# A change to a kernel

A Trainium2 kernel in raw Bass. Each change is traced through the code before it is run; then its result is given, and at the end why.

## The inputs

From the reference program:

~~~python
D_MODEL = 1024
BATCH = 1
SEQ = 1024
DEPTH = 1
HEAD_DIM = 64
ATTN_HEADS = 8
ATTN_W = ATTN_HEADS * HEAD_DIM
CONV_W = 256
MEM_HEADS = 4
MEM_W = MEM_HEADS * HEAD_DIM
MIX_W = ATTN_W + CONV_W + MEM_W
N_MEM = 256
DILATED_PATTERNS = ((128, 1), (512, 4), (2048, 16))
ROPE_THETA = 500000.0
ROT_DIM = HEAD_DIM // 4
CONV_K = 31
FFN_CONV_K = 3
D_FF = 2816
IN_COLS = 3 * ATTN_W + 2 * CONV_W + MEM_W
SPLITS = (ATTN_W, 2 * ATTN_W, 3 * ATTN_W, 3 * ATTN_W + 2 * CONV_W)
NORM_EPS = 1e-6
NEG_INF = -1e30
GRID_W = 64
CTX_LEN = 256
ROPE_THETA_2 = 10000.0
F32 = jnp.float32
A_HEADS = 4
A_QK = HEAD_DIM
A_V = 2 * HEAD_DIM
A_QBLOCK = 128
B_HEADS = 4
B_DK = HEAD_DIM // 2
B_DV = HEAD_DIM
B_GATE_RANK = 16
B_GATE_TAU = 16.0
B_CHUNK = 64
C_HEADS = 4
C_DH = HEAD_DIM
NA_ROWS = 8
NA_COLS = 16
A_WIDTH = A_HEADS * A_V
B_WIDTH = B_HEADS * B_DV
C_WIDTH = C_HEADS * C_DH
MIX_WIDTH = A_WIDTH + B_WIDTH + C_WIDTH
IN_WIDTH = sum(IN_SIZES)
N_GROUPS = 4
EXPERTS_PER_GROUP = 8
TOP_K = 2
def setup_inputs(seed=0):
    out = dict(first_inputs(seed))
    for name, value in second_inputs(seed + 1).items():
        if name != "x":
            out[name + "_2"] = value
    return out
def setup_inputs(seed=0):
    import zlib
    import numpy as np
    out = dict(_drawn_inputs(seed))
    spreads = {}
    factors = {'mix_norm_g': 5.757,
     'mem_norm_g': 8.0,
     'q_norm_g': 8.0,
     'k_norm_g': 8.0,
     'mq_norm_g': 8.0,
     'mk_norm_g': 8.0,
     'conv_dw_b': 4.134,
     'conv_ln_g': 5.199,
     'conv_ln_b': 6.263,
     'ffn_norm_g': 3.53,
     'ffn_dw_b': 3.458,
     'b_mod_2': 2.802,
     'norm1_g_2': 8.0,
     'norm2_g_2': 5.651,
     'diff_lambda_2': 4.728,
     'diff_sub_g_2': 43.133,
     'gla_w_decay_2': 3.892,
     'gla_b_decay_2': 8.0,
     'gla_norm_g_2': 8.0,
     'na_rel_bias_2': 64.0,
     'b_router_group_2': 8.0,
     'b_router_expert_2': 27.761,
     'final_g_2': 8.823}
    for name, (base, spread) in spreads.items():
        noise = np.random.default_rng([zlib.crc32(name.encode()), seed]).standard_normal(out[name].shape)
        drawn = base * np.exp(spread * noise) if base else spread * noise
        out[name] = jnp.asarray(drawn.astype(out[name].dtype))
    for name, factor in factors.items():
        out[name] = (out[name] * factor).astype(out[name].dtype)
    return out
~~~

## The kernel

This version passes the check below. Parts that the changes do not touch are left out, as marked.

~~~python
from contextlib import ExitStack
import numpy as np
import concourse.bass as bass
from concourse import mybir
F32 = mybir.dt.float32
I32 = mybir.dt.int32
U32 = mybir.dt.uint32
U8 = mybir.dt.uint8
ACT = mybir.ActivationFunctionType
ALU = mybir.AluOpType
AX = mybir.AxisListType
P = 128
T = 1024
D = 1024
KD = D // P
NMEM = 256
NCTX = 256
FF = 2816
KF = FF // P
BANK = 512
EPS = 1e-6
NEG = -1e30
SCALE = 64.0 ** -0.5
class Phase:
# ... lines 25 to 32 left out
    def sb(self, name, shape, dt=F32):
        return self.ctx.enter_context(self.nc.sbuf_tensor(f"{self.tag}_{name}", shape, dt))
    def ps(self, name, shape, dt=F32):
        return self.ctx.enter_context(self.nc.psum_tensor(f"{self.tag}_{name}", shape, dt))
    def sem(self, name):
        self.sems.append(self.nc.alloc_semaphore(f"{self.tag}_{name}"))
        return self.sems[-1]
class Steps:
    def __init__(self, eng, sem):
        self.eng, self.sem, self.n, self.i, self.k = eng, sem, 0, None, 0
# ... lines 43 to 47 left out
    def done(self, ins):
        ins.then_inc(self.sem, 1)
        if self.i is None:
            self.n += 1
            self.eng.wait_ge(self.sem, self.n)
        else:
            self.k += 1
            self.eng.wait_ge(self.sem, self.i * self.per + (self.n + self.k))
# ... lines 56 to 59 left out
def cols(ap):
    return [ap[:, k, :] for k in range(ap.shape[1])]
# ... lines 62 to 79 left out
        for dst, src, sem in self.copies:
            sp.dma_start(dst, src).then_inc(sem, 16)
def head_norm(nc, tag, cst, x, gain, blk=64, eps_rows=None, gate=None, ahead=None):
# ... lines 83 to 176 left out
def attention(nc, tag, cst, pairs, q, keys, v, KT, bias=None, diff=None, window=None, scratch=None, ahead=None, scale_q=False,
# ... lines 178 to 180 left out
    I = pairs * tiles
# ... lines 182 to 197 left out
    with Phase(nc, tag) as ph:
# ... lines 199 to 227 left out
        def slot(t, x):
            if window is None:
                return x
            return window[t][x] - first_tile(t // 4) if x < seen - 2 else x + 1
        with nc.Block() as block:
# ... lines 233 to 325 left out
            def _(act):
# ... lines 327 to 334 left out
                def keep(i, g):
# ... lines 336 to 341 left out
                    for a, b in zip(cuts, cuts[1:]):
                        ins = nc.scalar.activation(
# ... lines 344 to 358 left out
            def _(dve):
                st = Steps(dve, step)
                V = nc.vector
                def top(i, u):
# ... lines 363 to 369 left out
                    if bias is not None:
                        b = bias[1](dve, bias_ready, m, u, t)
                        ins = V.tensor_tensor_reduce(p, s, b, 1.0, 3.0e38, ALU.add, ALU.min, low)
                    else:
                        ins = V.tensor_scalar(p, s, 1.0 if diff is None else -SCALE, 3.0e38, ALU.mult, ALU.min, accum_out=low)
# ... lines 375 to 406 left out
def near_biases(near, tab, made, near_in):
    classes = [(0, 8, 0), (1, 6, 0), (2, 4, 1), (6, 2, 2), (7, 0, 2)]
    first = [c[0] for c in classes]
    def of(t):
        return max(x for x in range(5) if first[x] <= t)
# ... lines 412 to 429 left out
def front(nc, din, cst, pack, vec, vecs, n, proj, conv, km, v, vm, spare):
# ... lines 431 to 438 left out
    half = 15
    with Phase(nc, tag) as ph:
# ... lines 441 to 457 left out
        S = ph.ps("S", [P, T])
# ... lines 459 to 470 left out
        x_squared, sum_added, scaled, tile_done, dve_kept, act_kept, S_ready, S_free, M_ready, M_free = (ph.sem(s) for s in (
# ... lines 472 to 481 left out
        def wait_kept(eng, j):
            if kept_by_act[j]:
                eng.wait_ge(act_kept, sum(kept_by_act[:j + 1]))
            else:
                eng.wait_ge(dve_kept, j + 1 - sum(kept_by_act[:j + 1]))
# ... lines 487 to 491 left out
        with nc.Block() as block:
# ... lines 493 to 536 left out
            def _(pe):
                def begin(j):
                    if j < 16:
                        pe.wait_ge(w_ready[j % R], 16 * (j // R + 1))
                    if j >= 2:
                        wait_kept(pe, j - 2)
# ... lines 543 to 671 left out
            def _(act):
# ... lines 673 to 681 left out
                def root(b):
# ... lines 683 to 686 left out
                    else:
# ... lines 688 to 690 left out
                        for a in (0, BANK):
                            g = a // 16
                            ins = nc.scalar.activation(roots[g:g + r, {"q": 0, "k": 1, "m": 0}[b], a:a + BANK],
                                                       M[g:g + r, a:a + BANK], ACT.Sqrt, bias=cst["eps"][g:g + r], scale=1.0 / 64)
                        ins.then_inc(rooted, 1)
                    act.wait_ge(rooted, {"q": 1, "k": 2, "m": 3, "km": 4}[b])
                    act.sem_inc(M_free, 1)
# ... lines 698 to 714 left out
                act.sem_inc(M_free, 1)
                act.wait_ge(S_ready, S_no["rstd"] + 1)
                nc.scalar.activation(rstd[:], S[:], ACT.Copy).then_inc(rstd_ready, 1)
                act.wait_ge(rstd_ready, 1)
                act.sem_inc(S_free, 1)
# ... lines 720 to 736 left out
                act.sem_inc(M_free, 1)
# ... lines 738 to 740 left out
                for c in range(2):
                    act.wait_ge(centred, c + 1)
                    nc.scalar.activation(lnsq[:, c, :], conv[:, c, :], ACT.Square).then_inc(ln_squared, 1)
                act.wait_ge(S_ready, S_no["mrstd"] + 1)
                nc.scalar.activation(mrstd[:], S[:, 0:NMEM], ACT.Copy).then_inc(mrstd_ready, 1)
                act.wait_ge(mrstd_ready, 1)
                act.sem_inc(S_free, 1)
# ... lines 748 to 751 left out
                act.sem_inc(S_free, 1)
# ... lines 753 to 769 left out
            def _(dve):
                st = Steps(dve, step)
                V = nc.vector
                def keep(j):
                    kind, c = tiles[j]
                    dve.wait_ge(tile_done, j + 1)
                    if kind == "p":
                        V.tensor_tensor(proj[:, c, :], acc[:, j % 2, :], rstd[:], ALU.mult).then_inc(dve_kept, 1)
                    else:
                        V.tensor_tensor(km[:, c, :], acc[:, j % 2, 0:NMEM], mrstd[:], ALU.mult).then_inc(dve_kept, 1)
# ... lines 780 to 784 left out
                def convolve(c, x0, x1):
# ... lines 786 to 792 left out
                    if x1 == 30:
                        dve.sem_inc(conved, 1)
# ... lines 795 to 814 left out
                def invert(b):
# ... lines 816 to 819 left out
                    for a in (0, BANK):
                        g = a // 16
                        r = roots[g:g + (4 if b == "m" else 8), {"q": 0, "k": 1, "m": 0}[b], a:a + BANK]
                        ins = V.reciprocal(r, r)
                    ins.then_inc(inverted, 1)
                def norm(b, i):
# ... lines 826 to 829 left out
                    ins = V.scalar_tensor_tensor(out=x, in0=src, scalar=gain, in1=x, op0=ALU.mult, op1=ALU.mult)
                    ins.then_inc(normed, 1)
                    dve.wait_ge(normed, H_no[b, i] + 1)
                    if b != "km" or i == 1:
                        dve.sem_inc(S_free, 1)
# ... lines 835 to 840 left out
                for k in range(KD):
                    dve.wait_ge(x_in[k], 16)
                    dve.wait_ge(x_squared, k + 1)
                    V.tensor_scalar(n[:, k, :], n[:, k, :], vecs["mix_g"][:, k:k + 1], None, ALU.mult).then_inc(scaled, 1)
                    if k == 0:
                        dve.sem_inc(sum_added, 1)
# ... lines 847 to 852 left out
                for g in (0, 32):
                    ins = V.tensor_copy(heads[g:g + 8], cst["ident"][g:g + 8, g:g + 8].unsqueeze(2).broadcast_to([8, 8, 64]))
                ins.then_inc(heads_ready, 1)
# ... lines 856 to 898 left out
                dve.sem_inc(S_free, 1)
# ... lines 900 to 924 left out
                norm("m", 0)
                norm("m", 1)
                invert("km")
# ... lines 928 to 934 stand in the diff
    items = [("po", j) for j in range(n_po)] + [("f", 0, 0), ("tok",), ("f", 0, 1), ("rstd",)]
    pos = {x: p for p, x in enumerate(items)}
    by_act = [x[0] in ("tok", "rstd") for x in items]
    with Phase(nc, tag) as ph:
        low = V[:, KF * P:KF * P + 4 * T].rearrange("p (k t) -> p k t", k=4)
# ... lines 940 to 942 left out
        sq = up[:, 1, 0:2 * T].rearrange("p (a t) -> p a t", a=2)
        ssum = rstd = ph.sb("ssum", [P, T])
        tok = ph.sb("tok", [P, TT])
# ... lines 946 to 951 stand in the diff
        ring = ph.ps("ring", [P, 4, T])
        banks = ring[:].rearrange("p r (a n) -> p (r a) n", a=2)
        B = [[x[:, :, y * BANK:(y + 1) * BANK] for y in range(2)] for x in (low, high[:])]
        tsum = [h[:, 2 * a:2 * a + 2, :].rearrange("p a (b n) -> p (a b) n", b=2) for a in range(4)]
        p1, u2 = (low[:, k, BANK:2 * BANK] for k in range(2))
        end = KF * P + 4 * T
        wsum = [[V[:, a * BANK:(a + 1) * BANK] for a in range(4)],
                [low[:, 2, BANK:2 * BANK], V[:, 4 * BANK:5 * BANK], low[:, 3, BANK:2 * BANK], V[:, end:end + BANK]]]
        wsum = [[x.rearrange("p (k n) -> p k n", k=4) for x in row] for row in wsum]
        up_ready = [ph.sem("up_ready0"), ph.sem("up_ready1")]
# ... lines 962 to 967 stand in the diff
            if by_act[p]:
                eng.wait_ge(act_kept, sum(by_act[:p + 1]))
            else:
                eng.wait_ge(dve_kept, p + 1 - sum(by_act[:p + 1]))
# ... lines 972 to 978 stand in the diff
            w = up[:, i % 2, 0:W].rearrange("p (k s n) -> p k s n", k=KD, s=2)
            return w[:, 4 * half:4 * half + 4, s, :]
        def wait_product_kept(eng, i, j):
# ... lines 982 to 985 left out
        with nc.Block() as block:
            @block.sync
            def _(sp):
                def load_up(i):
                    if i == 1:
                        sp.wait_ge(sum_added, KD)
                    if i >= 2:
                        sp.wait_ge(hid_done, i - 1)
# ... lines 994 to 1000 stand in the diff
                    sp.dma_start(h_dram[:, k, :], h[:, k, :]).then_inc(h_stored, 16)
                for i in range(1, n_up):
                    load_up(i)
                sp.wait_ge(done, product_done(n_up - 1, 2))
                sp.dma_start(w_down, din["w_down"][0]).then_inc(down_ready, 16)
                sp.wait_ge(done, product_done(n_up - 1, 6))
                sp.dma_start(h[:], h_dram).then_inc(h_back, 16)
# ... lines 1008 to 1023 stand in the diff
                    for t in range(TT):
                        mm = nc.tensor.matmul(slot(("tok",))[:, t:t + 1], ssum[:, t * P:(t + 1) * P], cst["ones"][:, 0:1],
                                              start=True, stop=True)
                    mm.then_inc(tok_ready, 1)
                def spread():
                    begin(("rstd",))
                    pe.wait_ge(tok_inverted, 1)
                    for a in (0, BANK):
                        mm = nc.tensor.matmul(slot(("rstd",))[:, a:a + BANK], cst["ones"],
# ... lines 1033 to 1035 left out
                for s in range(2):
                    x = ("f", 0, s)
                    begin(x)
                    for a in (0, BANK):
                        if a:
                            (token_sums, spread)[s]()
                        for k in range(KD):
                            if (s, a) == (0, 0):
                                pe.wait_ge(scaled, k + 1)
                            mm = nc.tensor.matmul(slot(x)[:, a:a + BANK], up[:, 0, (2 * k + s) * P:(2 * k + s + 1) * P],
                                                  n[k][:, a:a + BANK], start=(k == 0), stop=(k == KD - 1))
                    mm.then_inc(done, 1)
                for i in range(1, n_up):
                    pe.wait_ge(up_ready[i % 2], 16 * (i // 2 + 1))
                    s1, s2, s3, s4 = wsum[i % 2]
                    products = [(quarter(i, 0, 0), B[0][0]), (quarter(i, 0, 1), B[1][0]), (s2, tsum[1]), (s3, tsum[2]),
                                (s1, tsum[0]), (s4, B[1][1]), (quarter(i, 1, 1), tsum[3])]
                    for j, (wj, bj) in enumerate(products):
# ... lines 1054 to 1060 left out
                            if i == 1:
                                pe.wait_ge(tsum_ready, 1)
                        for k in range(4):
                            mm = nc.tensor.matmul(bank(i, j), wj[:, k, :], bj[:, k, :], start=(k == 0), stop=(k == 3))
# ... lines 1065 to 1071 stand in the diff
                    nc.scalar.activation(ssum[:] if k == 0 else sq[:, k % 2, :], h[:, k, :], ACT.Square).then_inc(squared, 1)
                act.wait_ge(tok_ready, 1)
                nc.scalar.activation(tok[:], slot(("tok",))[:, 0:TT], ACT.Sqrt, bias=cst["eps"], scale=1.0 / D).then_inc(act_kept, 1)
                act.wait_ge(rstd_ready, 1)
                nc.scalar.activation(rstd[:], slot(("rstd",)), ACT.Copy).then_inc(act_kept, 1)
                for i in range(n_up):
                    taps = up[:, i % 2, W:W + 8]
                    if i:
# ... lines 1080 to 1082 left out
                        nc.scalar.activation(p1, bank(i, 0), ACT.Copy).then_inc(p1_kept, 1)
                    for s in range(2):
                        if i:
                            act.wait_ge(raw_ready, 2 * (i - 1) + s + 1)
                        else:
                            wait_kept(act, pos["f", i, s])
# ... lines 1089 to 1096 left out
            def _(dve):
                st = Steps(dve, step)
                V_ = nc.vector
                def add_square(k):
                    dve.wait_ge(squared, k + 1)
                    if k == 0:
                        dve.sem_inc(sum_added, 1)
# ... lines 1104 to 1117 stand in the diff
                V_.tensor_tensor(diag, cst["ident"].unsqueeze(1).broadcast_to([P, TT, P]),
                                 tok[:].unsqueeze(2).broadcast_to([P, TT, P]), ALU.mult).then_inc(tok_inverted, 1)
                dve.wait_ge(h_stored, 16 * KD)
                st.done(V_.tensor_tensor(tsum[0], B[0][1], B[0][0], ALU.subtract))
                st.done(V_.tensor_tensor(tsum[1], B[1][1], tsum[0], ALU.subtract))
                V_.tensor_tensor(tsum[2], B[1][1], B[0][1], ALU.subtract)
                V_.tensor_tensor(tsum[3], tsum[1], B[1][0], ALU.subtract).then_inc(tsum_ready, 1)
                dve.wait_ge(tsum_ready, 1)
                dve.wait_ge(act_kept, 2)
                def weight_sums(i):
                    s1, s2, s3, s4 = wsum[i % 2]
# ... lines 1129 to 1131 left out
                    st.done(V_.tensor_tensor(s1, quarter(i, 1, 0), quarter(i, 1, 1), ALU.add))
                    st.done(V_.tensor_tensor(s2, s1, quarter(i, 0, 0), ALU.subtract))
                    V_.tensor_tensor(s3, quarter(i, 0, 0), quarter(i, 1, 0), ALU.subtract)
                    V_.tensor_tensor(s4, quarter(i, 0, 1), s2, ALU.subtract).then_inc(wsum_ready, 1)
                def assemble(i):
# ... lines 1137 to 1141 left out
                    def kept(ins, j):
                        ins.then_inc(product_kept, 1)
                        dve.wait_ge(product_kept, 6 * (i - 1) + j)
                    dve.wait_ge(p1_kept, i)
                    kept(add(raw[:, 0, first], 1, p1), 1)
                    kept(add(u2, 2, p1), 2)
                    kept(add(p1, 3, u2), 3)
                    st.done(add(u2, 4, u2))
                    kept(add(raw[:, 1, last], 4, p1), 4)
                    if i + 1 < n_up:
                        weight_sums(i + 1)
                    kept(add(raw[:, 0, last], 5, u2), 5)
                    V_.tensor_tensor(raw[:, 0, :], raw[:, 0, :], rstd[:], ALU.mult).then_inc(raw_ready, 1)
                    kept(add(raw[:, 1, first], 6, p1, ALU.subtract), 6)
                    V_.tensor_tensor(raw[:, 1, :], raw[:, 1, :], rstd[:], ALU.mult).then_inc(raw_ready, 1)
                for i in range(n_up):
                    taps = up[:, i % 2, W:W + 8]
                    if i:
# ... lines 1160 to 1166 stand in the diff
                        dve.wait_ge(middle, 2 * i + s + 1)
                        st.done(V_.scalar_tensor_tensor(out=y[:, s, 1:T], in0=raw[:, s, 0:T - 1],
                                                        scalar=taps[:, 4 * s:4 * s + 1], in1=y[:, s, 1:T], op0=ALU.mult,
# ... lines 1170 to 1173 left out
                        if s == 0:
                            dve.sem_inc(conved, 1)
                    dve.wait_ge(silu_done, i + 1)
                    V_.tensor_tensor(hidden[:, i, :], y[:, 0, :], y[:, 1, :], ALU.mult).then_inc(hid_done, 1)
def down_and_in(nc, din, vecs, cst, h, hidden, V, w_down, down_ready, mod, gains, pr, pc, v2, vr, h_dram, h_back):
# ... lines 1179 to 1185 left out
    pos = {x: p for p, x in enumerate(tiles)}
    first_q, first_r = n_fd, n_fd + len(order)
    with Phase(nc, tag) as ph:
# ... lines 1189 to 1207 left out
        d_ready = [down_ready, ph.sem("d_ready1")]
        ph.sems.append(down_ready)
# ... lines 1210 to 1213 left out
        done, dve_kept, act_kept, c_done, multiplied, summed, gains_ready, squared, sum_added, step = (ph.sem(s) for s in (
            "done", "dve_kept", "act_kept", "c_done", "multiplied", "summed", "gains_ready", "squared", "sum_added", "step"))
        tok_ready, tok_root, tok_inverted, spread, scaled, normed = (ph.sem(s) for s in (
# ... lines 1217 to 1220 left out
        def wait_kept(eng, p):
            if p < n_fd:
                eng.wait_ge(dve_kept, p + 1 if p < n_fd - 1 else n_fd + 1)
            else:
                eng.wait_ge(act_kept, p - n_fd + 1)
        with nc.Block() as block:
            @block.sync
            def _(sp):
# ... lines 1229 to 1231 left out
                def load_down(j):
                    sp.dma_start(wd[j % 2], din["w_down"][j]).then_inc(d_ready[j % 2], 16)
# ... lines 1234 to 1236 left out
                def swap(y):
                    c = turned[y]
                    wait_kept(sp, pos["q", c])
# ... lines 1240 to 1247 left out
                for j in range(n_fd):
# ... lines 1249 to 1257 left out
                    if j < n_fd - 1:
                        sp.wait_ge(dve_kept, j + 1)
                        sp.dma_start(h_dram[:, j, :], h[:, j, :]).then_inc(h_stored, 16)
                    else:
                        for x in range(2):
                            sp.wait_ge(dve_kept, j + 1 + x)
                            sp.dma_start(h_dram[:, j, x * BANK:(x + 1) * BANK], h[:, j, x * BANK:(x + 1) * BANK]).then_inc(
# ... lines 1265 to 1288 left out
            def _(pe):
                def begin(x):
                    if pos[x] >= 2:
                        wait_kept(pe, pos[x] - 2)
                    return acc[:, pos[x] % 2, :]
# ... lines 1294 to 1325 left out
                def half(y, x, at_k=None, then=None):
# ... lines 1327 to 1340 left out
                half(0, 1).then_inc(done, 1)
                half(1, 1).then_inc(done, 1)
# ... lines 1343 to 1372 left out
            def _(act):
# ... lines 1374 to 1381 left out
                def square(k):
                    act.wait_ge(dve_kept, k + 1)
# ... lines 1384 to 1390 left out
                def shift(x):
                    for k in range(KD):
                        act.wait_ge(scaled, KD * x + k + 1)
                        hx = h[:, k, x * BANK:(x + 1) * BANK]
                        nc.scalar.activation(hx, hx, ACT.Identity, bias=mod[:, k, 0:1]).then_inc(normed, 1)
                def keep(c):
                    act.wait_ge(done, pos["q", c] + 1)
                    ins = nc.scalar.activation(pr[:, c, :], acc[:, pos["q", c] % 2, 0:T], ACT.Silu if c >= 15 else ACT.Copy)
                    if c < 8:
                        ins = nc.scalar.activation(pc[:, c, :], acc[:, pos["q", c] % 2, T:T + NCTX], ACT.Copy)
                    ins.then_inc(act_kept, 1)
# ... lines 1402 to 1408 left out
                for x in range(2):
                    act.wait_ge(dve_kept, n_fd + x)
# ... lines 1411 to 1434 left out
                for c, t in rows:
                    p = pos["r", c, t]
                    act.wait_ge(done, p + 1)
                    if c == 0:
                        ins = nc.scalar.activation(v2[:, t, 0:BANK], acc[:, p % 2, 0:BANK], ACT.Copy)
                    else:
                        nc.scalar.activation(v2[:, t, BANK:768], acc[:, p % 2, 0:256], ACT.Copy)
                        ins = nc.scalar.activation(vr[:, t, :], acc[:, p % 2, 256:BANK], ACT.Copy)
                    ins.then_inc(act_kept, 1)
            @block.vector
            def _(dve):
# ... lines 1446 to 1456 left out
                def add_square(k):
                    dve.wait_ge(squared, k + 1)
                    if k == 0:
                        dve.sem_inc(sum_added, 1)
                    else:
                        V_.tensor_tensor(ssum[:], ssum[:], sq[:, k % 2, :], ALU.add).then_inc(sum_added, 1)
                        dve.wait_ge(sum_added, k + 1)
                def normalize(x):
# ... lines 1465 to 1470 left out
                    for k in range(KD):
# ... lines 1472 to 1476 left out
                        V_.scalar_tensor_tensor(out=hx, in0=hx, scalar=a1[:, k:k + 1], in1=X[:, x, :], op0=ALU.mult,
                                                op1=ALU.mult).then_inc(scaled, 1)
# ... lines 1479 to 1553 left out
BR = 96
# ... lines 1555 to 1564 left out
def gla_and_out(nc, tag, cst, vecs, din, h, h_dram, gate2, others, w, dec_in, wb, xb, pr, pc, rows, V):
# ... lines 1566 to 1574 left out
    with Phase(nc, tag) as ph:
# ... lines 1576 to 1583 left out
        S = ph.sb("S", [P, 2, C, 4 * 64])
# ... lines 1585 to 1602 left out
        scaled, args, powers, weighed, keys_ready, turned, kT_ready, decays, qe_ready = (ph.sem(s) for s in (
# ... lines 1604 to 1618 left out
        with nc.Block() as block:
# ... lines 1620 to 1748 left out
            def _(act):
# ... lines 1750 to 1762 left out
                for d in range(2):
                    end = sums[:, d, 0:T].rearrange(chunk, t=P)[:, :, (P - 1 if d == 0 else 0)]
                    ins = nc.scalar.activation(decay[:, d, :], end, ACT.Exp, scale=1.0 / 16)
# ... lines 1766 to 1770 left out
                def keep(n):
                    m = GLA_HALVES[n - 1]
                    for u in range(4):
# ... lines 1774 to 1776 left out
                        for r in range(0, P, m):
                            to = r ^ m
                            ins = nc.scalar.activation(at_unit(u // 2, u % 2)[r:r + m, :, to:to + m],
# ... lines 1780 to 1809 left out
            def _(dve):
# ... lines 1811 to 1826 left out
                def arguments(n):
                    m = GLA_HALVES[n - 1]
                    nb = T // (2 * m)
                    half = "p (n h m) -> p n h m"
                    F, B = f.rearrange(half, h=2, m=m), b.rearrange(half, h=2, m=m)
# ... lines 1832 to 1842 left out
                def keep(n):
# ... lines 1844 to 1847 left out
                    for u in range(4):
# ... lines 1849 to 1851 left out
                        if n == 0:
                            ins = V_.scalar_tensor_tensor(out=dst, in0=src, scalar=2.0, in1=mask, op0=ALU.mult, op1=ALU.mult)
                        else:
                            kept_until(dve, 4 * n + u - 4)
                            ins = V_.copy_predicated(dst, mask, src)
                        ins.then_inc(kept_dve, 1)
                def state(j):
# ... lines 1859 to 1862 left out
                    if i == 0:
                        ins = V_.tensor_copy(S[:, d, c, :], u)
                    else:
                        before = c - 1 if d == 0 else c + 1
                        dve.wait_ge(u_used, j - 1)
                        ins = V_.scalar_tensor_tensor(out=S[:, d, c, :], in0=S[:, d, before, :],
# ... lines 1869 to 1938 left out
def route(nc, tag, cst, vecs, din, h, mixed, wb, big, V, mod, a2, r, h2_dram, wu, u_ready, xb, x_ready):
# ... lines 1940 to 1943 left out
    with Phase(nc, tag) as ph:
# ... lines 1945 to 1956 left out
        lg, pen, le, cand, both, cumx = (carve(TT, x) for x in (36, E_, E_, E_, E_, E_))
# ... lines 1958 to 1969 left out
        S = ph.ps("S", [P, 2, BANK])
# ... lines 1971 to 1977 left out
        done, half_done, added, squared, sum_added, logits_ready, logits_kept, logits_turned, summed, rooted, rstd_ready = (ph.sem(s) for s in (
            "done", "half_done", "added", "squared", "sum_added", "logits_ready", "logits_kept", "logits_turned", "summed", "rooted", "rstd_ready"))
# ... lines 1980 to 1982 left out
        with nc.Block() as block:
# ... lines 1984 to 2058 left out
                nc.tensor.matmul(pre_ps, cst["before"], both.rearrange("p t e -> p (t e)"), start=True, stop=False)
# ... lines 2060 to 2066 left out
            def _(act):
                for j in range(n - 1):
# ... lines 2069 to 2072 left out
                    if j == 2:
                        act.wait_ge(row_made, 1)
                        nc.scalar.activation(r["gate5"][0:BR], S[0:BR, :, 0:4 * BR], ACT.Copy)
                        for g in range(GR):
                            ins = nc.scalar.activation(r["gate5"][BR:P, :, g * P:(g + 1) * P], S[BR:P, :, 4 * BR:BANK], ACT.Copy)
# ... lines 2078 to 2109 left out
            def _(dve):
# ... lines 2111 to 2114 left out
                def add_square(k):
                    dve.wait_ge(squared, k + 1)
                    if k == 0:
                        dve.sem_inc(sum_added, 1)
                    else:
                        V_.tensor_tensor(ssum, ssum, sq[:, k % 2, :], ALU.add).then_inc(sum_added, 1)
                        dve.wait_ge(sum_added, k + 1)
# ... lines 2122 to 2216 left out
                V_.tensor_copy(r["slot"], slotf)
                dve.wait_ge(ids_ready, 1)
                V_.tensor_copy(r["ids"][:, 0:NB], ids_ps).then_inc(ids_kept, 1)
def experts(nc, tag, cst, din, r, ids, h2_dram, y_dram, y_filled, wu, u_ready, xb, x_ready, y, hid, a2, shift):
# ... lines 2221 to 2223 left out
    with Phase(nc, tag) as ph:
# ... lines 2225 to 2243 left out
        with nc.Block() as block:
# ... lines 2245 to 2350 left out
            def _(act):
                nb = used(act)
                for s, n in ((stored[0], 16 * PARTS), (stored[1], 16 * PARTS), (xT_ready, 1), (silu_done, 1)):
                    act.sem_inc(s, n)
                def keep_x(i, u):
                    act.wait_ge(turned, i * 2 + (u + 2))
                    act.wait_ge(up_done, i * 2 + (u + 1))
                    for k in range(KD):
                        ins = nc.scalar.activation(xT[:, u, k, :], x_ps[:, k, 0:BR], ACT.Identity, bias=shift[:, k:k + 1],
                                                   scale=a2[:, k:k + 1])
                    ins.then_inc(xT_ready, 1)
# ... lines 2362 to 2391 left out
                act.sem_inc(y_kept, 1)
            @block.vector
            def _(dve):
                nb = used(dve)
                dve.sem_inc(hid_ready, 1)
                dve.sem_inc(hT_ready, 1)
                dve.sem_inc(y_kept, 1)
# ... lines 2399 to 2426 left out
                dve.sem_inc(hid_ready, 1)
def combine(nc, tag, cst, r, y_dram, h, out):
    NF, NX, NS = 3, 3, 4
    with Phase(nc, tag) as ph:
# ... lines 2431 to 2438 left out
        summed, mixed, squared, rooted, inverted, finished, gates_ready, step = (ph.sem(s) for s in (
            "summed", "mixed", "squared", "rooted", "inverted", "finished", "gates_ready", "step"))
        low, pg = ph.sb("low", [P, TT]), ph.sb("pg", [P, TT])
        with nc.Block() as block:
            @block.gpsimd
            def _(pool):
                for t in range(TT):
                    if t >= NF:
                        pool.wait_ge(mixed, t - NF + 1)
# ... lines 2448 to 2452 left out
            def _(pe):
                def residual(t):
                    if t >= NS:
                        pe.wait_ge(mixed, t - NS + 1)
# ... lines 2457 to 2472 left out
            def _(dve):
                def mix(t):
# ... lines 2475 to 2477 left out
                    nc.vector.scalar_tensor_tensor(out=x[:, t % NX, :], in0=f[:, t % NF, 1, :],
                                                   scalar=r["gate"][:, 1, t:t + 1],
                                                   in1=x_ps[:, t % NS].rearrange("p a n -> p (a n)"), op0=ALU.mult,
                                                   op1=ALU.add).then_inc(mixed, 1)
# ... lines 2482 to 2502 left out
            def _(act):
                for t in range(TT):
                    act.wait_ge(mixed, t + 1)
# ... lines 2506 to 2516 left out
def second_block(nc, din, cst, vecs, h, mod, neg_lam, sub_g, pr, pc, v2, vr, o2_first):
    with ExitStack() as ctx:
            def sb(name, shape, dt=F32):
                return ctx.enter_context(nc.sbuf_tensor(name, shape, dt))
# ... lines 2521 to 2534 left out
def experts_block(nc, din, cst, vecs, h, h_dram, mod, a2, big, pc, vr, V, w_o2, dec_in, y_dram, y_filled, out, stack):
    with ExitStack() as outer:
        def keep(name, shape, dt=F32):
            return outer.enter_context(nc.sbuf_tensor(name, shape, dt))
        h2_dram = nc.dram_tensor("h2_dram", (T, D), F32).ap()
        slot, gates = keep("slot", [P, 2, TT], I32), keep("gates", [P, 2, TT])
# ... lines 2541 to 2549 left out
        with nc.sbuf_tensor("wb", [P, KD, 2 * P], F32) as wb:
# ... lines 2551 to 2563 left out
    before = np.triu(np.ones((P, P)), 1).astype(f)
# ... lines 2565 to 2594 left out
def program(nc, din, out, upto=99):
    small, tables = constants()
    with ExitStack() as ctx:
        def sb(name, shape, dt=F32):
            return ctx.enter_context(nc.sbuf_tensor(name, shape, dt))
        width = sum(a.shape[1] for a in small.values())
        pack = sb("pack", [P, width])
        cst, o = {}, 0
# ... lines 2603 to 2606 left out
        vecs, o = {}, 0
# ... lines 2608 to 2612 left out
        h_dram = nc.dram_tensor("h_dram", (P, KD, T), F32).ap()
        y_filled, x_back, h_back, down_ready = (nc.alloc_semaphore(x) for x in ("y_filled", "x_back", "h_back", "down_ready"))
# ... lines 2615 to 2617 left out
        with ExitStack() as stack:
            def inner(name, shape, dt=F32):
                return stack.enter_context(nc.sbuf_tensor(name, shape, dt))
            big = inner("big", [P, KF, T])
            proj, conv = big[:, 0:14, :], big[:, 14:16, :]
# ... lines 2623 to 2625 left out
            front(nc, din, cst, pack, vec, vecs, h, proj, conv, km, v, vm, big[:, 21, :])
            if upto == 1:
                return
            with nc.sbuf_tensor("dil", [P, 1920], F32) as dil, nc.semaphore("dil_in") as dil_in:
# ... lines 2630 to 2639 left out
                attention(nc, "a1", cst, 4, proj[:, 4:8, :], [(proj[:, 8:12, :], T)], v, T // P, bias=(None, dilated),
                          second=h[:].rearrange("p k t -> p (k t)"))
            V = inner("V", [P, (TT + 2) * 768])
            with ExitStack() as short:
                w_po = Weights(nc, lambda name, shape: short.enter_context(nc.sbuf_tensor(name, shape, F32)), "po",
# ... lines 2645 to 2652 stand in the diff
            flat = big[:].rearrange("p a n -> p (a n)")
            pr = big[:, 0:17, :]
            pc = flat[:, 17 * T:19 * T].rearrange("p (a n) -> p a n", a=8)
            vr = flat[:, 19 * T:19 * T + (TT + 2) * 256].rearrange("p (t n) -> p t n", n=256)
            v2 = V[:].rearrange("p (t n) -> p t n", n=768)
            down_and_in(nc, din, vecs, cst, h, big, V, V[:, 0:KF * P], down_ready, mod, (a1[:], ac[:], a2[:], shc[:]), pr, pc, v2,
                        vr, h_dram, h_back)
# ... lines 2660 to 2666 left out
            second_block(nc, din, cst, vecs, h, mod, neg_lam, sub_g[:], pr, pc, v2, vr, o2_first)
            experts_block(nc, din, cst, vecs, h, h_dram, mod, a2[:], big, pc, vr, V, (w_o2, w_o2_ready), dec_in, y_dram, y_filled, out, stack)
VECS = [("mix_g", KD), ("mem_g", KD), ("ffn_g", KD), ("q_g", 10), ("mk_g", 2),
# ... lines 2670 to 2672 left out
def lay_out(x):
    def col(a):
        return a.reshape(-1, P).T
    def wtiles(w):
        K, M = w.shape[0] // P, w.shape[1] // P
        return w.reshape(K, P, M, P).transpose(2, 1, 0, 3).reshape(M, P, K * P)
# ... lines 2679 to 2682 left out
    v = {"mix_g": col(x["mix_norm_g"][0]), "mem_g": col(x["mem_norm_g"][0]), "ffn_g": col(x["ffn_norm_g"][0]),
         "q_g": np.stack([np.tile(x[g][0], 2) for g, m in (("q_norm_g", 4), ("k_norm_g", 4), ("mq_norm_g", 2))
                          for _ in range(m)], axis=1),
         "mk_g": np.stack([np.tile(x["mk_norm_g"][0], 2)] * 2, axis=1),
         "cv_w": x["conv_dw_w"][0].T.reshape(2, P, 31).transpose(1, 0, 2).reshape(P, 62),
         "cv_b": col(x["conv_dw_b"][0]), "ln_g": col(x["conv_ln_g"][0]), "ln_b": col(x["conv_ln_b"][0])}
    d = {"pack": np.concatenate(list(small.values()), axis=1), "dilated": tables["dilated"],
         "x": x["x"][0].T.reshape(KD, P, T).transpose(1, 0, 2),
         "mem": x["mem"][0].T.reshape(KD, P, NMEM).transpose(1, 0, 2),
         "positions": x["positions"][0],
# ... lines 2693 to 2699 stand in the diff
    more(x, d, v, tables, col, wtiles, wrows)
    d["vec"] = np.concatenate([v[name] for name, _ in VECS], axis=1)
    return {k: np.ascontiguousarray(a) for k, a in d.items()}
def more(x, d, v, tables, col, wtiles, wrows):
    w = x["w_in_2"][0]
    at_ = dict(zip(("qa", "ka", "va", "qb", "kb", "vb", "rb", "gb", "qn", "kn", "vn"),
                   np.split(w, np.cumsum((512, 512, 512, 128, 128, 256, 256, 32, 256, 256)), axis=1)))
    pad = np.zeros((D, 96), w.dtype)
    d["w_in2"] = wtiles(np.concatenate([at_["ka"], at_["kn"], at_["kb"], at_["gb"], pad, at_["qa"], at_["qn"],
                                        at_["qb"], at_["rb"]], axis=1))
    d["w_v2"] = wrows(np.concatenate([at_["va"], at_["vn"], at_["vb"]], axis=1))
# ... lines 2711 to 2720 left out
    d["gla_masks"] = np.stack([((i // (2 * m_) == j // (2 * m_)) & (i // m_ != j // m_)).astype(np.uint8) for m_ in GLA_HALVES],
                              axis=1)
# ... lines 2723 to 2744 left out
    din = {k: nc.dram_tensor(f"in_{k}", a.shape, mybir.dt.from_np(a.dtype), kind="ExternalInput").ap()
           for k, a in arrays.items()}
# ... lines 2747 to 2751 left out
~~~

## The check

Each version is built for the chip and then run in the instruction-level simulator with its race detector on. The run must end, and the outputs must be finite and agree with the reference within bounds. A version can fail by a data race, a semaphore race, a deadlock, NaN or inf, wrong values, a read of memory that it has not written, or a refusal by the build. The simulator fills memory that was never written with NaN and refuses most reads of bytes that still belong to an earlier tile.

## Change 1, to the kernel above

~~~diff
--- before.py
+++ after.py
@@ -928,7 +928,7 @@
                 rope(1)
                 norm("km", 0)
                 norm("km", 1)
-def mid(nc, din, vecs, cst, h, mixed, hidden, po, V, w_down, down_ready, x_back, h_dram, h_back):
+def mid(nc, din, vecs, cst, h, hidden, po, V, w_down, down_ready, x_back, h_dram, h_back):
     tag = "fm"
     W = KD * 2 * P
     n_po, n_up = KD, KF
@@ -946,6 +946,14 @@
         wp, wp_ready = po.w, po.ready
         ph.sems += wp_ready
         flat = wp[:].rearrange("p r k n -> p (r k n)")
+        mixed = [hidden[:, 4:8, :], hidden[:, 12:16, :]]
+        po_B = [[x[:, :, y * BANK:(y + 1) * BANK] for y in range(2)] for x in mixed]
+        po_T = [hidden[:, x:x + 2, :].rearrange("p a (b n) -> p (a b) n", b=2) for x in (8, 10, 16, 18)]
+        po_S = [[hidden[:, 2 * x + y // 2, y % 2 * BANK:(y % 2 + 1) * BANK].rearrange("p (k n) -> p k n", k=4) for y in range(4)]
+                for x in range(2)]
+        po_P = [hidden[:, 20, x * BANK:(x + 1) * BANK] for x in range(2)]
+        po_U = [hidden[:, 21, x * BANK:(x + 1) * BANK] for x in range(2)]
+        first_half, last_half = slice(0, BANK), slice(BANK, T)
         raw = flat[:, 0:2 * T].rearrange("p (s t) -> p s t", s=2)
         y = flat[:, 2 * T:4 * T].rearrange("p (s t) -> p s t", s=2)
         diag = flat[:, 0:T].rearrange("p (t n) -> p t n", t=TT)
@@ -962,6 +970,7 @@
         done, dve_kept, act_kept, scaled, squared, sum_added, tok_ready, tok_inverted, rstd_ready, step = (ph.sem(s) for s in (
             "done", "dve_kept", "act_kept", "scaled", "squared", "sum_added", "tok_ready", "tok_inverted", "rstd_ready", "step"))
         middle, conved, silu_done, hid_done = (ph.sem(s) for s in ("middle", "conved", "silu_done", "hid_done"))
+        po_done, po_kept, po_tsum, po_wsum, po_first = (ph.sem(s) for s in ("po_done", "po_kept", "po_tsum", "po_wsum", "po_first"))
         h_stored, tsum_ready, wsum_ready, p1_kept, product_kept, raw_ready = (ph.sem(s) for s in (
             "h_stored", "tsum_ready", "wsum_ready", "p1_kept", "product_kept", "raw_ready"))
         def wait_kept(eng, p):
@@ -972,7 +981,11 @@
         def slot(x):
             return ring[:, pos[x] % 4, :]
         def product_done(i, j):
-            return n_po + 2 + 7 * (i - 1) + j + 1
+            return 2 + 7 * (i - 1) + j + 1
+        def po_bank(m, j):
+            return banks[:, (7 * m + j + 4) % 8, :]
+        def po_quarter(m, tile, half):
+            return wp[:, (2 * m + tile) % 4, 4 * half:4 * half + 4, :]
         def bank(i, j):
             return banks[:, (7 * (i - 1) + j) % 8, :]
         def quarter(i, s, half):
@@ -994,7 +1007,7 @@
                     sp.dma_start(up[:, i % 2], din["w_up"][i]).then_inc(up_ready[i % 2], 16)
                 load_up(0)
                 for j in range(4, n_po):
-                    sp.wait_ge(done, j - 3)
+                    sp.wait_ge(po_done, 7 * (j // 2 - 1))
                     sp.dma_start(wp[:, j % 4], din["w_out"][j].rearrange("p (k n) -> p k n", k=KD)).then_inc(wp_ready[j % 4], 16)
                 for k in range(KD):
                     sp.wait_ge(dve_kept, k + 1)
@@ -1008,16 +1021,30 @@
             @block.tensor
             def _(pe):
                 def begin(x):
-                    if pos[x] >= 4:
-                        wait_kept(pe, pos[x] - 4)
-                for j in range(n_po):
-                    pe.wait_ge(wp_ready[j % 4], 16 * (j // 4 + 1))
-                    begin(("po", j))
-                    for a in (0, BANK):
-                        for k in range(KD):
-                            mm = nc.tensor.matmul(slot(("po", j))[:, a:a + BANK], wp[:, j % 4, k, :], mixed[k][:, a:a + BANK],
-                                                  start=(k == 0), stop=(k == KD - 1))
-                    mm.then_inc(done, 1)
+                    if x == ("f", 0, 0):
+                        pe.wait_ge(po_kept, 7 * (n_po // 2 - 1) + 1)
+                        pe.wait_ge(po_first, n_po // 2)
+                    else:
+                        pe.wait_ge(dve_kept, n_po)
+                for m in range(n_po // 2):
+                    for j in (2 * m, 2 * m + 1):
+                        pe.wait_ge(wp_ready[j % 4], 16 * (j // 4 + 1))
+                    s1, s2, s3, s4 = po_S[m % 2]
+                    products = [(po_quarter(m, 0, 0), po_B[0][0]), (s4, po_B[1][1]), (po_quarter(m, 0, 1), po_B[1][0]),
+                                (s1, po_T[0]), (s3, po_T[2]), (s2, po_T[1]), (po_quarter(m, 1, 1), po_T[3])]
+                    for j, (wj, bj) in enumerate(products):
+                        if m and j < 3 and (m, j) != (1, 0):
+                            pe.wait_ge(po_kept, 7 * (m - 1) + (0, 1, 6)[j])
+                        if m and j == 1:
+                            pe.wait_ge(po_first, m)
+                        if j == 1:
+                            pe.wait_ge(po_wsum, m + 1)
+                        if m == 0 and j >= 3:
+                            pe.wait_ge(po_tsum, (1, 2, 3, 4)[j - 3])
+                        for k in range(4):
+                            mm = nc.tensor.matmul(po_bank(m, j), wj[:, k, :], bj[:, k, :], start=(k == 0),
+                                                  stop=(k == 3))
+                        mm.then_inc(po_done, 1)
                 def token_sums():
                     begin(("tok",))
                     pe.wait_ge(sum_added, KD)
@@ -1065,7 +1092,15 @@
                         mm.then_inc(done, 1)
             @block.scalar
             def _(act):
+                def keep_first(m):
+                    act.wait_ge(po_done, 7 * m + 1)
+                    nc.scalar.activation(po_P[m % 2], po_bank(m, 0), ACT.Copy).then_inc(po_first, 1)
+                keep_first(0)
                 for k in range(KD):
+                    if k % 2 == 0 and k // 2 + 1 < n_po // 2:
+                        if k >= 2:
+                            act.wait_ge(dve_kept, k)
+                        keep_first(k // 2 + 1)
                     act.wait_ge(dve_kept, k + 1)
                     if k >= 3:
                         act.wait_ge(sum_added, k - 1)
@@ -1104,14 +1139,52 @@
                     else:
                         V_.tensor_tensor(ssum[:], ssum[:], sq[:, k % 2, :], ALU.add).then_inc(sum_added, 1)
                         dve.wait_ge(sum_added, k + 1)
+                def po_sums(m):
+                    s1, s2, s3, s4 = po_S[m % 2]
+                    A = [[po_quarter(m, x, y) for y in range(2)] for x in range(2)]
+                    for j in (2 * m, 2 * m + 1):
+                        dve.wait_ge(wp_ready[j % 4], 16 * (j // 4 + 1))
+                    st.done(V_.tensor_tensor(s1, A[1][0], A[1][1], ALU.add))
+                    st.done(V_.tensor_tensor(s2, s1, A[0][0], ALU.subtract))
+                    V_.tensor_tensor(s3, A[0][0], A[1][0], ALU.subtract)
+                    V_.tensor_tensor(s4, A[0][1], s2, ALU.subtract).then_inc(po_wsum, 1)
+                po_sums(0)
+                for out_, in0, in1, n_ in ((po_T[0], po_B[0][1], po_B[0][0], 1), (po_T[2], po_B[1][1], po_B[0][1], 2),
+                                           (po_T[1], po_B[1][1], po_T[0], 3), (po_T[3], po_T[1], po_B[1][0], 4)):
+                    V_.tensor_tensor(out_, in0, in1, ALU.subtract).then_inc(po_tsum, 1)
+                    dve.wait_ge(po_tsum, n_)
                 dve.wait_ge(x_back, 16)
-                for k in range(n_po):
-                    dve.wait_ge(done, k + 1)
-                    V_.tensor_tensor(h[:, k, :], slot(("po", k)), h[:, k, :], ALU.add).then_inc(dve_kept, 1)
-                    dve.wait_ge(dve_kept, k + 1)
-                    V_.tensor_scalar(n[k], h[:, k, :], vecs["ffn_g"][:, k:k + 1], None, ALU.mult).then_inc(scaled, 1)
-                    if k:
-                        add_square(k - 1)
+                u, v = po_U
+                for m in range(n_po // 2):
+                    ca, cb = 2 * m, 2 * m + 1
+                    h11, h12, h21, h22 = (h[:, c, x] for c in (ca, cb) for x in (first_half, last_half))
+                    def of(j):
+                        dve.wait_ge(po_done, 7 * m + j + 1)
+                        return po_bank(m, j)
+                    def kept(ins, j):
+                        ins.then_inc(po_kept, 1)
+                        dve.wait_ge(po_kept, 7 * m + j)
+                    dve.wait_ge(po_first, m + 1)
+                    kept(V_.tensor_tensor(h11, h11, po_P[m % 2], ALU.add), 1)
+                    kept(V_.tensor_tensor(h11, of(2), h11, ALU.add), 2)
+                    if m + 1 < n_po // 2:
+                        po_sums(m + 1)
+                    kept(V_.tensor_tensor(u, of(5), po_P[m % 2], ALU.add), 3)
+                    kept(V_.tensor_tensor(v, of(4), u, ALU.add), 4)
+                    st.done(V_.tensor_tensor(u, of(3), u, ALU.add))
+                    st.done(V_.tensor_tensor(h22, h22, v, ALU.add))
+                    kept(V_.tensor_tensor(h22, of(3), h22, ALU.add), 5)
+                    st.done(V_.tensor_tensor(h12, h12, u, ALU.add))
+                    kept(V_.tensor_tensor(h12, of(1), h12, ALU.add), 6)
+                    dve.sem_inc(dve_kept, 1)
+                    V_.tensor_scalar(n[ca], h[:, ca, :], vecs["ffn_g"][:, ca:ca + 1], None, ALU.mult).then_inc(scaled, 1)
+                    st.done(V_.tensor_tensor(h21, h21, v, ALU.add))
+                    kept(V_.tensor_tensor(h21, h21, of(6), ALU.subtract), 7)
+                    dve.sem_inc(dve_kept, 1)
+                    V_.tensor_scalar(n[cb], h[:, cb, :], vecs["ffn_g"][:, cb:cb + 1], None, ALU.mult).then_inc(scaled, 1)
+                    if m:
+                        add_square(ca - 1)
+                    add_square(ca)
                 add_square(KD - 1)
                 dve.wait_ge(act_kept, 1)
                 st.done(V_.reciprocal(tok[:], tok[:]))
@@ -1160,7 +1233,7 @@
                         assemble(i)
                     for s in range(2):
                         if i == 0:
-                            dve.wait_ge(done, n_po + s + 1)
+                            dve.wait_ge(done, s + 1)
                             V_.tensor_tensor(raw[:, s, :], slot(("f", i, s)), rstd[:], ALU.mult).then_inc(dve_kept, 1)
                             if s == 1:
                                 weight_sums(1)
@@ -2645,8 +2718,7 @@
                                din["w_out"], KD, KD)
                 x_again = Loads([(h[:], din["x"], x_back)], w_po)
                 attention(nc, "am", cst, 2, proj[:, 12:14, :], [(km, NMEM)], vm, NMEM // P, ahead=x_again)
-                mixed = cols(proj[:, 4:8, :]) + cols(conv) + cols(proj[:, 12:14, :])
-                mid(nc, din, vecs, cst, h, mixed, big, w_po, V, V[:, 0:KF * P], down_ready, x_back, h_dram, h_back)
+                mid(nc, din, vecs, cst, h, big, w_po, V, V[:, 0:KF * P], down_ready, x_back, h_dram, h_back)
             if upto == 2:
                 return
             modulation_scalars(nc, "mi", cst, vecs, neg_lam[:], sub_g[:])
@@ -2693,7 +2765,7 @@
          "w_in": wtiles(np.concatenate([w_in[:, 1536:2048], w_in[:, 0:1024], w_in[:, 2048:2304]], axis=1)),
          "w_v": wrows(w_in[:, 1024:1536]),
          "w_km": wtiles(x["w_mem_kv"][0][:, 0:256]), "w_vm": wrows(x["w_mem_kv"][0][:, 256:512]),
-         "w_out": wtiles(x["w_out"][0]), "w_down": wtiles(x["w_down"][0])}
+         "w_out": wtiles(np.concatenate([x["w_out"][0][0:512], x["w_out"][0][768:1024], x["w_out"][0][512:768]], axis=0)), "w_down": wtiles(x["w_down"][0])}
     up = x["w_up"][0].reshape(KD, P, 2, KF, P).transpose(3, 1, 0, 2, 4).reshape(KF, P, KD * 2 * P)
     taps = np.concatenate([x["ffn_dw_w"][0], x["ffn_dw_b"]], axis=0).reshape(4, 2, KF, P).transpose(2, 3, 1, 0)
     d["w_up"] = np.concatenate([up, taps.reshape(KF, P, 8)], axis=2)
~~~

### Trace

1. The diff by hunk.
   - `mid` loses the argument `mixed`.
   - Views of `hidden` (which is `big`) appear: `mixed` tiles 4:8 and 12:16, `po_T` 8-11 and 16-19, `po_S` 0-3, `po_P` 20, `po_U` 21.
   - Five semaphores are added: `po_done`, `po_kept`, `po_tsum`, `po_wsum`, `po_first`.
   - `product_done` drops `n_po`; `po_bank` and `po_quarter` are new.
   - The sync queue waits on `po_done` before it reloads `wp`.
   - PE: `begin` is rewritten, and eight tiles of 16 matmuls become four groups of seven products.
   - ACT: `keep_first` copies product 0 to `po_P`.
   - DVE: `po_sums`, four T sums, and an assembly into `h`; the first `done` wait becomes `s + 1`.
   - The caller drops `mixed`, and the `w_out` rows are permuted.

2. Algebra. With A[tile][half] and B[half][token half], `po_sums` gives s1=A21+A22, s2=s1-A11, s3=A11-A21, s4=A12-s2. The T sums are T0=B12-B11, T2=B22-B12, T1=B22-T0, T3=T1-B21. Products j=0..6 are A11B11, s4B22, A12B21, s1T0, s3T2, s2T1, A22T3. DVE forms h11 += P0+P2; u=P5+P0; v=P4+u; u=P3+u; h22 += v+P3; h12 += u+P1; h21 += v-P6. Expanding u+P1 and v-P6 gives C12 and C21 of the Winograd scheme, and v+P3 gives C22. All four quadrants match.

3. Does the K order still fit? The old `mixed` was proj 4:8, conv (big 14:16), proj 12:14. The new order is big 4:8, 12:14, 14:16. The weight rows become 0:512, 768:1024, 512:768, so memory rows meet tiles 12-13 and conv rows meet 14-15. The orders agree.

4. Shapes. A `po_T` view is 2 tiles folded to [P,4,512], like a `po_B` view. A `po_S` view is 512 columns folded to [P,4,128], like `po_quarter`. `h[:, c, slice]` and each bank are [P,512]. Each DVE op takes at most one PSUM input, and `po_P` and `po_U` are SBUF. The Trainium skill's PSUM page limits a matmul output to one 2 KiB bank, and 512 fp32 fill exactly one.

5. Is the scratch in `hidden` free? It avoids tiles 4-7 and 12-15, which hold the live operands. Tiles 8-11 were keys of the finished "a1" attention. The layout of `km`, `v` and `vm` is left out, but their last printed reader is attention "am", before `mid`. Every scratch view is written before it is read: S by `po_sums`, T by the four ops, P by ACT, U by kept 3 and 4. The first `hidden[:, i, :]` write follows the `f` products, which PE issues after all `po` products; the skill's TensorE page says matmuls complete in program order. No overlap remains.

6. Banks. `(7m+j+4)%8` gives m=0: 4,5,6,7,0,1,2; m=1: 3,4,5,6,7,0,1; m=2: 2,3,4,5,6,7,0; m=3: 1..7. Product (m,j>=1) reuses the bank of (m-1,j-1).
   - j=1 reuses P0's bank; `po_first >= m` covers its only reader, ACT.
   - j=2 reuses P1's bank, read by kept 6; the wait is 7(m-1)+6.
   - j=3..6 reuse the banks of products 2..5, whose readers are kept 2, the u step plus kept 5, kept 4 and kept 3. All precede kept 6.
   - (2,0) reuses bank 2 of (0,6); the wait is 7*1+0=7, and kept 7 of m=0 reads it. (3,0) waits 14 for (1,6), bank 1.
   - (1,0) takes bank 3, unused before.

7. Hand-over to `ring`. ("f",0,0) is position 8, slot 0, banks 0 and 1. Bank 0 was (2,6), read at kept 21; bank 1 was (3,0), read by ACT. `begin` waits 22 and `po_first` 4. The other items use banks 2-7 and wait `dve_kept` 8, raised only after kept 28. ACT's last bank read was (3,0), covered by the wait above. This closes.

8. Weight slots. j=4,5 wait `po_done` 7, that is all of m=0; j=6,7 wait 14. DVE also reads slots 0 and 1 in `po_sums(0)`. PE waits `po_wsum` 1 before its second product, and that increment sits on s4, after s1-s3 on the FIFO Vector queue. s4 reads s2 only after `st.done`. DVE waits `wp_ready` itself: for m=2, slots 0,1 need 32. `po_S[(m+1)%2]` was last read by group m-1; DVE has passed `of(2)` of group m, so `po_done` is at least 7m+3.

9. Can ACT overwrite `po_P` too early? `keep_first(2)` at k=2 waits `dve_kept` 2, raised after kept 7 of m=0, so both reads of `po_P[0]` are over. `keep_first(3)` waits 4, which covers m=1. `keep_first(1)` writes the other buffer. On the other side DVE waits `po_first` m+1 before it reads.

10. Deadlock. DVE m=0 reaches `add_square(0)` and needs squared 1. ACT must first pass `keep_first(1)` at `po_done` 8; (1,0) needs only slots 2,3 and PE's earlier work, whose T and S sums are already issued. DVE m=1 calls `add_square(1)` and `add_square(2)`; ACT k=2 needs `po_done` 15, whose (2,0) needs kept 7, already given. At m=2, ACT k=3 needs `sum_added` 2, already reached; k=4 needs `po_done` 22, hence kept 14, and `sum_added` 3. m=3 has no further `keep_first`; k=5..7 follow `sum_added` 4..6. Squares called are 0; 1,2; 3,4; 5,6; then 7, so `sum_added` ends at 8. No cycle.

11. DVE ordering inside a group. Every intermediate has `kept` or `st.done` before its next reader. `dve_kept` is raised by a sequencer op, which alone would not show completion, but kept 6 and kept 7 have been waited on and h11 and h22 before them. For ca, h11 and h12 are complete; for cb, h22 completed at kept 5 and h21 at kept 7. The ACT squares, the stores of `h` and the `scaled` ops therefore see whole rows. `u` and `v` are rewritten in the next group only after their readers were waited on.

12. Later counts. `done` now receives two `f` increments, then seven per i; `product_done(1,0)` is 3, which matches. `dve_kept` is 8 after the groups and 9, 10 after raw; `pos` still contains the `po` items, so `wait_kept` yields 9 and 10. `diag` and `raw` alias wp slots 0 and 1, and are written after kept 28, when every reader is finished. Left-out waits are not printed; those using `product_done` move with it.

13. Weighing. No fault follows from the printed lines. The riskiest access is PE's reuse of the bank of P0, read by ACT rather than DVE; `pe.wait_ge(po_first, m)` closes it, and `po_first` 4 closes it at the hand-over. Residual risk lies in the left-out lines and in fp32 rounding, small beside the bounds expected. The forecast is that the version passes.

Verdict before the run: it passes the check (chance of passing: 86 in 100).

### Result

The version passed the check. It also gave the right result on a Trainium2 chip.

## Why change 1 passed

A near version failed with a data race:

~~~text
PsumBankConflict: PSUM bank conflict (core 0): DVE READ(fm_ring) and the earlier Activation READ(fm_ring) both use PSUM bank 4, partitions 0-31, and nothing orders them: the earlier instruction is Activation instruction #308 and engine DVE is only synchronized with Activation instructions through #307.
Prior Instruction I-4585 : ACT Activation wait:S[fm_po_done]>=1 out=[dt.float32@big_set+20480:[[22528, 128], [1, 512]]] in=[dt.float32@fm_ring_set+2048:[[4096, 128], [1, 512]], 0, 1, 0] func=ActivationFunctionType.Copy  update:S[fm_po_first]++1
[cut]
~~~

From that version to this one:

~~~diff
--- before.py
+++ after.py
@@ -1165,9 +1165,9 @@
                         ins.then_inc(po_kept, 1)
                         dve.wait_ge(po_kept, 7 * m + j)
-                    kept(V_.tensor_tensor(h11, of(0), h11, ALU.add), 1)
+                    dve.wait_ge(po_first, m + 1)
+                    kept(V_.tensor_tensor(h11, h11, po_P[m % 2], ALU.add), 1)
                     kept(V_.tensor_tensor(h11, of(2), h11, ALU.add), 2)
                     if m + 1 < n_po // 2:
                         po_sums(m + 1)
-                    dve.wait_ge(po_first, m + 1)
                     kept(V_.tensor_tensor(u, of(5), po_P[m % 2], ALU.add), 3)
                     kept(V_.tensor_tensor(v, of(4), u, ALU.add), 4)
~~~

The riskiest spot is product 0 of each group, which two engines could want. `keep_first` has ACT copy `po_bank(m, 0)` to `po_P[m % 2]`, and DVE needs the same values. In this version DVE never reads product 0 from its bank: `dve.wait_ge(po_first, m + 1)` stands before `kept(V_.tensor_tensor(h11, h11, po_P[m % 2], ALU.add), 1)`, so it reads the SBUF copy only after ACT's increment on completion.

The near version read `of(0)` there. `of` waits `po_done` at 7m+1, the same value ACT waits for, and the `po_first` wait came only later. For m=0, `po_bank(0, 0)` is bank 4; the message names bank 4, the ACT copy with `S[fm_po_done]>=1` and `S[fm_po_first]++1`, and an unordered DVE read. Both are reads, and the PSUM page of the Trainium skill counts reads against reads of one bank and quadrant as a collision.

The same change leaves ACT as the only reader of bank (m,0), so PE's reuse of it has to come after ACT's copy; `pe.wait_ge(po_first, m)` before product 1, and `pe.wait_ge(po_first, n_po // 2)` at the hand-over to the ring, wait for that copy.

The trace in hindsight. The forecast was right. Steps 6, 7 and 9 decided it: ACT is the only reader of P0's bank, `po_first` guards its reuse, and DVE waits `po_first` m+1 before reading `po_P`.
Step 8 holds: the S set rewritten is that of group m-1, whose last product is number 7m, so `po_done` at 7m+3 is more than needed; for m=0, set 1 has no earlier reader and nothing has to be waited for.
Step 5 rested on left-out layouts of `km`, `v` and `vm`, and step 12 on unprinted waits; the pass settles both for the simulator, and the chip run gave the right result.

To carry over. When one engine copies a PSUM bank out and a second engine needs the same values, check that the two engines' accesses to the same bank and quadrant are ordered one after the other, even if both only read, and that any read of the copy is ordered after the copy.
